# A change to a kernel

A Trainium2 kernel in raw Bass. Each change is traced through the code before it is run; then its result is given, and at the end why.

## The inputs

From the reference program:

~~~python
D_MODEL = 1024
BATCH = 1
SEQ = 512
DEPTH = 2
GRID_W = 64
CTX_LEN = 256
HEAD_DIM = 64
N_HEADS_A = 8
N_KV_A = 2
N_HEADS_B = 8
N_KV_B = 2
BRANCH_WIDTH = 512
CONV_K = 3
WINDOW = 128
Q_BLOCK = 128
N_BRANCH = 3
N_EXPERTS = 16
EXPERT_HIDDEN = 1024
CAPACITY_FACTOR = 2
ROPE_BASE = 10000.0
EPS = 1e-6
NEG_INF = -1e30
KV_A = N_KV_A * HEAD_DIM
KV_B = N_KV_B * HEAD_DIM
KV_END = 2 * KV_A + 2 * KV_B
OFF_QA = KV_END
OFF_QB = OFF_QA + N_HEADS_A * HEAD_DIM
OFF_CONV = OFF_QB + N_HEADS_B * HEAD_DIM
OFF_GATE = OFF_CONV + 3 * BRANCH_WIDTH
PROJ_WIDTH = OFF_GATE + N_BRANCH * D_MODEL
DEPTH_2 = 1
A_HEADS = D_MODEL // (2 * HEAD_DIM)
A_KV_HEADS = max(1, A_HEADS // 4)
A_WINDOW = 128
B_HEADS = D_MODEL // (2 * HEAD_DIM)
B_PATTERNS = ((128, 1), (512, 4), (2048, 16))
BLOCK = 128
ROPE_THETA = 10000.0
NEG = -1e30
A_WIDTH = A_HEADS * HEAD_DIM
A_KV_WIDTH = A_KV_HEADS * HEAD_DIM
B_WIDTH = B_HEADS * HEAD_DIM
MIX_WIDTH = A_WIDTH + B_WIDTH
IN_WIDTH = sum(IN_SPLITS)
def setup_inputs(seed=0):
    out = dict(first_inputs(seed))
    for name, value in second_inputs(seed + 1).items():
        if name != "x":
            out[name + "_2"] = value
    return out
def setup_inputs(seed=0):
    import zlib
    import numpy as np
    out = dict(_drawn_inputs(seed))
    spreads = {}
    factors = {'ctx': 3.119,
     'g_mix': 4.549,
     'g_ffn': 5.887,
     'qg_a': 8.0,
     'kg_a': 8.0,
     'qg_b': 8.0,
     'kg_b': 8.0,
     'sink_b': 8.0,
     'norm_gain_2': 2.706,
     'q_norm_a_2': 8.0,
     'k_norm_a_2': 8.0,
     'sinks_a_2': 8.0,
     'q_norm_b_2': 8.0,
     'k_norm_b_2': 8.0}
    for name, (base, spread) in spreads.items():
        noise = np.random.default_rng([zlib.crc32(name.encode()), seed]).standard_normal(out[name].shape)
        drawn = base * np.exp(spread * noise) if base else spread * noise
        out[name] = __import__('jax').numpy.asarray(drawn.astype(out[name].dtype))
    for name, factor in factors.items():
        out[name] = (out[name] * factor).astype(out[name].dtype)
    return out
~~~

## The kernel

This version passes the check below. Parts that the changes do not touch are left out, as marked.

~~~python
from contextlib import ExitStack
import numpy as np
import concourse.bass as bass
from concourse import mybir
F32 = mybir.dt.float32
ALU = mybir.AluOpType
ACT = mybir.ActivationFunctionType
AX = mybir.AxisListType
P = 128
D = 1024
KD = D // P
NX, NC = 512, 256
# ... lines 13 to 28 left out
PB_ADA, PG_MIX, PG_FFN, PCONV, PQK, PEXTRA = 0, 48, 56, 64, 76, 80
SH1, SC1, GT1, SH2, SC2, GT2 = (8 * j for j in range(6))
C_ID, C_PICK, C_ROT, C_HEAD, C_MASK, C_IOTA = 0, 128, 136, 264, 392, 392 + 7 * P
# ... lines 32 to 75 left out
        self.sem, self.at = sem, {k: n + 1 for n, k in enumerate(keys)}
        assert len(self.at) == len(keys)
def program(nc, x, c, ctx_in, c_ctx, w_ada, b_ada, g_mix, g_ffn, w_in, qg_a, kg_a, qg_b, kg_b, sink_b, conv_w,
            w_branch, w_out, w_router, w_e_gate, w_e_up, w_e_down, norm_gain_2, w_in_2, q_norm_a_2, k_norm_a_2,
            sinks_a_2, q_norm_b_2, k_norm_b_2, w_out_2, consts, out):
    with ExitStack() as stack:
        def sb(name, shape):
            return stack.enter_context(nc.sbuf_tensor(name, shape, F32))
        def sem(name):
            return stack.enter_context(nc.semaphore(name))
        ps = stack.enter_context(nc.psum_tensor("ps", [P, 8 * 512], F32))
# ... lines 87 to 118 left out
        idx = stack.enter_context(nc.sbuf_tensor("idx", [P, 12], mybir.dt.uint32))
# ... lines 120 to 124 left out
        ident = con[:, C_ID:C_ID + P]
# ... lines 126 to 148 left out
        mod3 = mod[:].rearrange("p l (k w) -> p l k w", w=2)
# ... lines 150 to 162 left out
        gathered = [[vbuf[:, 0:D], vbuf[:, D:2 * D], merged[:, 0:D]], [merged[:, 0:D], merged[:, D:2 * D]]]
# ... lines 164 to 181 left out
        xs_pair = [hT[:, n * 2 * KD * P:(n + 1) * 2 * KD * P].rearrange("p (k s) -> p k s", k=KD) for n in range(2)]
# ... lines 183 to 315 left out
        def with_modulation(l, jobs):
# ... lines 317 to 334 left out
            return order + [k for _, k in due]
# ... lines 336 to 382 left out
        STREAMS = [(0, "x"), (0, "c"), (1, "x")]
# ... lines 384 to 388 left out
        def event(name, keys):
            return Count(sem(name), keys)
# ... lines 391 to 396 left out
        acc_ready = event("squares_added", STREAMS)
        square_added = event("square_added", list(range(1, KD - 1)))
        lgT_ready = event("logits_copied", STREAMS)
        rtok_ready = event("token_scale_ready", STREAMS)
# ... lines 401 to 418 left out
        p_ready = event("exp_ready", [j + (a,) for j in of("E") for a in range(2)])
        sd_ready = event("sink_shifted", of("K"))
        sx_ready = event("sink_exp_ready", of("K"))
        rc_ready = event("row_sum_inverted", of("Q"))
        bank_jobs = [of("T", "R")[r::2] for r in range(2)]
        bank_of = {j: r for r in range(2) for j in bank_jobs[r]}
        tb_full = [event(f"turned_full{r}", bank_jobs[r]) for r in range(2)]
        tb_done = [event(f"turned_copied{r}", bank_jobs[r]) for r in range(2)]
        pv_done = event("values_summed", of("V"))
        oT_ready = event("outT_ready", of("O"))
        sig_ready = event("gate_sigmoid", of("gate", "silg"))
        gate_used = event("gate_used", of("branch", "silg"))
        ada_copied = event("modulation_copied", [j for j in of("adf") if j[3] == 3] + of("rsum"))
        ada_done = event("modulation_ready", of("adft", "adag"))
        acc_used = event("modulation_chunk_used", of("acc"))
        sil_sig = sem("cond_sigmoid")
        sil_ready = sem("cond_ready")
        aff_max, aff_exp = event("router_max", STREAMS), event("router_exp", STREAMS)
        aff_ready = event("router_softmax", STREAMS)
        picked, chosen_ready = event("tokens_picked", STREAMS), event("chosen_ready", STREAMS)
        tok_ready = event("tok_ready", of("tok"))
# ... lines 440 to 446 stand in the diff
        used, parts = [0] * 5, [0] * 5
        turn = [0]
        SIDE_BANK = [3072, 3584]
        HALF_ORDER = [("eg", 0), ("eu", 0), ("eg", 1), ("eu", 1), ("ed", 0), ("ed", 1)]
        def first_pieces(i):
            at = {}
            def put(u, *pieces):
                at.setdefault(u, []).extend(pieces)
            if i > 0:
                outs = [("out", i - 1, d) for d in range(KD)] + [("outc", i - 1, n) for n in range(4)]
                for n, p in enumerate(outs):
                    put(1 + n // 2, p)
            for k in range(4):
                put(9 + k, ("ht", i, k))
            if i + 1 < ROUNDS:
                put(16, ("in", i + 1, 0), ("ht", i, 4), ("ht", i, 5))
                put(17, ("ht", i, 6), ("in", i + 1, 1), ("ht", i, 7))
                for d in range(2, KD):
                    put(16 + d, ("in", i + 1, d))
            else:
                put(16, ("ht", i, 4), ("ht", i, 5))
# ... lines 468 to 474 left out
        for u in range(AHEAD):
            for part in range(2):
                FIRST_STEPS.append(("product", 0, "eg", 0, u, part))
# ... lines 478 to 482 left out
        for u in range(AHEAD):
            FIRST_STEPS.append(("product", 0, "eg", 0, u, "c"))
# ... lines 485 to 506 left out
        def first_copied(p):
            return {"in": first_in, "inc": first_in, "ht": first_turned, "out": first_added_out, "outc": first_added_out}[p[0]]
        def first_bank(p):
            return SIDE_BANK[FIRST_PIECES.index(p) % 2]
        def side_pieces(i):
            at = {}
            if i > 0:
                for d in range(KD):
                    at.setdefault(2 * d + 2, []).append(("out", i - 1, d))
            if i + 1 == ROUNDS:
                for d in range(6):
                    at[42 + d] = [("out", i, d, 0)]
            else:
                for d, r in enumerate((20, 22, 24, 26, 28, 30, 34, 38)):
                    at.setdefault(r, []).append(("in", i + 1, d))
            at.setdefault(28, []).append(("ht", i, 0))
            at.setdefault(37, []).append(("ht", i, 1))
            return at
        WEIGHT_ORDER = [("eg", 0), ("eu", 0), ("eg", 1), ("eu", 1), ("ed", 0), ("ed", 1)]
        PAIR_STEPS = []
        PAIR_STEPS += [("piece", ("in", 0, 0))]
        for i in range(ROUNDS):
# ... lines 529 to 534 stand in the diff
        PAIR_STEPS += [("piece", ("out", ROUNDS - 1, d, 0)) for d in (6, 7)]
        PAIR_STEPS += [("piece", ("out", ROUNDS - 1, d, 1)) for d in range(KD)]
        PIECES = [s[1] for s in PAIR_STEPS if s[0] == "piece" and s[1][0] != "ht"]
        pair_used = event("pair_chunk_used", [s[1:] for s in PAIR_STEPS if s[0] == "chunk"])
        piece_full = event("piece_full", PIECES)
        pair_turned = event("pair_hidden_turned", [s[1] for s in PAIR_STEPS if s[0] == "piece" and s[1][0] == "ht"])
        pair_copied = event("pair_hidden_copied", [("ht", i, p) for i in range(ROUNDS) for p in range(2)])
# ... lines 542 to 548 stand in the diff
            x, y = (0, 2048) if i % 2 == 0 else (2048, 0)
# ... lines 550 to 556 stand in the diff
        last_in = [None] * (RING + MORE)
        chunk_prev = []
        in_turn = []
        ring_count = [0]
        second_first = {}
        chunk_at = []
        chunk_end = []
        chunk_key = {}
        def second_place(r):
            if r in ONCE_AT:
                return RING + EARLY + LATE + ONCE_AT.index(r)
            if r == 0:
                in_turn.extend(range(RING, RING + EARLY))
                in_turn.extend((ring_count[0] + k) % RING for k in range(RING))
                in_turn.extend(range(RING + EARLY, RING + EARLY + LATE))
            in_turn.append(in_turn.pop(0))
            return in_turn[-1]
        def add_chunk(key, dmas, s=None):
            n = len(chunks)
            if s is None:
                s = ring_count[0] % RING
                ring_count[0] += 1
# ... lines 579 to 600 left out
        EXPERT_W = {"eg": w_e_gate, "eu": w_e_up, "ed": w_e_down}
# ... lines 602 to 616 left out
        def expert_loads(l, i, r, s):
            if l == 0:
                w, half, kk, pair = ROUND[0][r]
                return [(e, bass.AP(EXPERT_W[w].tensor, i * (D * FH) + ((2 * pair + e) * D + kk * 2 * P) * FH + half * 512,
# ... lines 621 to 623 left out
            if s == GAPS:
                return [(q, bass.AP(EXPERT_W[w].tensor, at + q // 2 * D * FH + q % 2 * 512, [[FH, P], [1, 512]])) for q in range(4)]
            if s in SPLIT:
                line = [[NC, 4], [1, NC]] if s == IN_XT else [[1, FH]]
                return [(e, bass.AP(EXPERT_W[w].tensor, at + e * D * FH, [[FH, P]] + line)) for e in range(2)]
            return [(0, bass.AP(EXPERT_W[w].tensor, at, [[FH, P], [D * FH, 2], [1, FH]]))]
# ... lines 630 to 767 left out
        def _(pe):
# ... lines 769 to 775 left out
            def keep_clock(b, n):
                for _ in range(n):
                    pe.matmul(ps[:, b:b + NX], ident, iota, start=True, stop=True)
# ... lines 779 to 815 left out
            def need(ev, key):
                pe.wait_ge(ev.sem, ev.at[key])
# ... lines 818 to 831 left out
            def run(j):
# ... lines 833 to 852 left out
                elif kind == "xt":
                    t, h = j[2:]
                    b = begin(j, SIDE)
                    for n in range(4):
                        mm = pe.transpose(ps[:, b + n * P:b + (n + 1) * P], xT[:, 4 * h + n, t * P:(t + 1) * P], ident)
# ... lines 858 to 932 left out
                elif kind == "pv":
# ... lines 934 to 936 left out
                    part(pe.transpose(ps[:, b:b + rows], prob[0:rows, l, 0:P], ident[0:rows, 0:rows]), j)
# ... lines 938 to 956 left out
                elif kind == "rb":
                    pe.wait_ge(s_router, 16 * (l + 1))
                    need(ada_done, ("adag", l, SH2 // 8))
                    b = begin(j)
                    for k in range(KD):
                        mm = pe.matmul(ps[0:E, b:b + 2], wr[:, k, :], mod3[:, l, SH2 + k, :], start=k == 0, stop=k == KD - 1)
# ... lines 963 to 989 left out
                elif kind == "lt":
# ... lines 991 to 993 left out
                    for t in range(t0, t1):
                        o = b + (t - t0) * E
                        mm = pe.transpose(ps[:, o:o + E], lgT[:, t * P:(t + 1) * P], ident[0:E, 0:E])
                    part(mm, j)
                elif kind == "tok":
                    t = j[2]
                    b = begin(j)
                    for k in range(KD):
                        mm = pe.transpose(ps[:, b + k * P:b + (k + 1) * P], xT[:, k, t * P:(t + 1) * P], ident)
                    part(mm, j)
                elif kind == "affT":
# ... lines 1005 to 1007 left out
                    for t in range(t0, t1):
                        o = b + (t - t0) * P
                        mm = pe.transpose(ps[0:GROUPS[j[2]] * E, o:o + P], copies[j[2]][:, t - t0].rearrange("p g e -> p (g e)"), ident)
# ... lines 1011 to 1030 left out
                elif kind == "S":
                    u = UNITS[l][j[2]]
                    q, k, _ = attn_bufs(l, u["br"])
# ... lines 1034 to 1043 left out
                elif kind == "T":
# ... lines 1045 to 1048 left out
                    for n, m in enumerate(range(2 * j[3], min(2 * j[3] + 2, len(u["tiles"])))):
                        for a in range(2):
                            o = b + (2 * n + a) * P
                            mm = pe.transpose(ps[:, o:o + P], scored(j[1], j[2], a, u)[:, m * P:(m + 1) * P], ident)
                    mm.then_inc(tb_full[bank_of[j]].sem, 1)
                elif kind == "R":
                    need(rc_ready, ("Q",) + j[1:])
                    b = begin_bank(j)
                    for g in range(4):
                        mm = pe.transpose(ps[:, b + g * P:b + (g + 1) * P], sq[:, g * P:(g + 1) * P], ident)
                    mm.then_inc(tb_full[bank_of[j]].sem, 1)
                elif kind == "V":
# ... lines 1061 to 1067 left out
                    if not late:
                        for r in range(2):
                            last = [t for t in bank_jobs[r] if t[0] == "T" and t[1] == l and t[2] // 2 == h]
                            if last:
                                need(tb_done[r], last[-1])
# ... lines 1073 to 1088 left out
            def experts_first():
                for slot in (HEAD_SUMS, SIDE):
                    pe.wait_ge(free[slot], used[slot])
                def piece(p):
# ... lines 1093 to 1099 left out
                    if kind == "in":
                        pe.wait_ge(rows_landed[0, "x"], 32 * (i + 1))
                        if i > 0:
                            pe.wait_ge(rows_landed[0, "c"], 16 * (i + 1))
                        for g in range(3 if i else 2):
                            mm = pe.transpose(ps[:, b + g * P:b + (g + 1) * P], gathered[0][g][:, n * P:(n + 1) * P], ident)
                    elif kind == "inc":
                        pe.wait_ge(rows_landed[0, "c"], 16)
                        for h in range(2):
                            d = 2 * n + h
                            mm = pe.transpose(ps[:, b + h * P:b + (h + 1) * P], gathered[0][2][:, d * P:(d + 1) * P], ident)
# ... lines 1111 to 1113 left out
                    elif kind == "ht":
                        pe.wait_ge(first_hidden.sem, first_hidden.at[i, n // 4])
                        for g in range(3):
                            mm = pe.transpose(ps[:, b + g * P:b + (g + 1) * P], hid[:, n // 4, g, n % 4 * P:(n % 4 + 1) * P], ident)
# ... lines 1118 to 1129 left out
                def set_clear(i, w, half):
                    if w == "eg" and half == 0 and i > 0:
# ... lines 1132 to 1134 left out
                    elif w == "eg" and half == 1:
# ... lines 1136 to 1140 left out
                for step in FIRST_STEPS:
# ... lines 1142 to 1144 left out
                    _, i, w, half, kk, sub = step
                    if step[1:] == (0, "eg", 0, 0, 0):
# ... lines 1147 to 1154 left out
                    if sub == 0:
                        last = ("ht", i, 2 * kk + 1) if w == "ed" else ("in", i, 2 * kk + 1)
                        need(first_copied(last), last)
# ... lines 1158 to 1179 left out
                for t in range(4):
                    mm = pe.matmul(ps[:, b + 2 * t:b + 2 * t + 2], h3[:, 0, t * P:(t + 1) * P], ones[:, 0:2], start=True, stop=True)
                part(mm, ("nsum", 1))
                b = begin(("norm", 1, "mix", 0))
                keep_clock(b, 1)
                need(factor_ready, 1)
                part(pe.matmul(ps[:, b:b + NX], ones[:, :], sq[:, 0:NX], start=True, stop=True), ("norm", 1, "mix", 0))
                for p in FIRST_PIECES[-2:]:
                    pe.wait_ge(first_added_out.sem, first_added_out.at[p])
            def experts_second():
                keep_clock(pair_bank("eg", 0, 0), 4)
                def piece(p):
                    kind, i, n = p[0:3]
                    if kind == "ht":
                        need(pair_hidden, (i, n))
                        b = pair_bank("ht", n, i)
                        for k in range(KD):
                            mm = pe.transpose(ps[:, b + k * P:b + (k + 1) * P], hid[:, n, k // 4, k % 4 * P:(k % 4 + 1) * P], ident)
                        mm.then_inc(pair_turned.sem, 1)
                        return
                    at = PIECES.index(p)
# ... lines 1201 to 1209 stand in the diff
                        need(pair_out, (i, pairs[-1]))
                        need(pair_weighted, i)
                        for g in pairs:
                            mm = pe.matmul(ps[:, b:b + NX], ye[:, g, n * P:(n + 1) * P], gTx[:, g, :], start=g == pairs[0], stop=g == pairs[-1])
                    mm.then_inc(piece_full.sem, 1)
                def bank_clear(i, w, pair):
                    if (w, pair) == ("eg", 0) and i > 0:
                        need(pair_in, ("in", i, KD - 1))
                    if (w, pair) in (("eg", 0), ("eu", 0)) and i > 0:
                        if w == "eg":
                            need(pair_copied, ("ht", i - 1, 1))
                        else:
                            need(pair_out, (i - 1, 0))
                    elif (w, pair) == ("eg", 1) and i > 0:
                        need(pair_out, (i - 1, 1))
                    elif (w, pair) == ("eu", 1):
                        need(pair_hidden, (i, 0))
                    elif w == "ed":
                        need(pair_copied, ("ht", i, pair))
                def first_raw(d):
                    if d == 0:
# ... lines 1231 to 1233 left out
                    need(hpre, (2, "mix", d, 0))
                    b = BANK[job[RAW[0]][0]]
                    mm = pe.matmul(ps[:, b:b + NX], ring3(slot)[:, d, 0:P], m3[:, d, 0:NX], start=d == 0, stop=d == KD - 1)
                    if d == KD - 1:
                        part(mm, RAW[0])
                        chunk_end[cn] = (full[job[RAW[0]][0]], job[RAW[0]][2])
                    b = BANK[job["norm", 2, "mix"][0]]
                    need(sq_ready, ("n", 2, "mix", d))
                    mm = pe.matmul(ps[:, b:b + NX], ones[:, :], h3[:, d, 0:NX], start=d == 0, stop=d == KD - 1)
                    if d == KD - 1:
                        part(mm, ("norm", 2, "mix"))
                for step in PAIR_STEPS:
                    if step[0] == "piece":
                        piece(step[1])
                        if step[1][0:2] == ("out", ROUNDS - 1) and step[1][3] and step[1][2] >= 3:
                            first_raw(step[1][2] - 3)
                        continue
                    _, i, w, pair, k = step
                    if k == 0:
                        bank_clear(i, w, pair)
                    b = pair_bank(w, pair, i)
# ... lines 1255 to 1262 stand in the diff
                            s0 = pair * P + e * CX
                            to = ps[e * CX:(e + 1) * CX, b + h * 512:b + (h + 1) * 512]
                            if slot == IN_XT:
                                to = to.rearrange("p (h f) -> p h f", h=2)
                            mm = pe.matmul(to, lhs[:, k, s0:s0 + CX], second_weights(slot, e, h),
                                           start=k == 0, stop=k == KD - 1, tile_position=(0, e * CX))
                    mm.then_inc(pair_used.sem, 1)
                    chunk_end[n] = (pair_used.sem, pair_used.at[step[1:]])
                for d in range(KD - 3, KD):
                    first_raw(d)
            pe.wait_ge(s_ident, 16)
            pe.wait_ge(s_cond, 32)
            b = begin(("cond", 0))
            part(pe.transpose(ps[:, b:b + 2 * KD], cond, ident[0:2 * KD, 0:2 * KD]), ("cond", 0))
            pe.wait_ge(s_x, 32)
            for d in range(KD):
                b = begin(("xT", d))
                for t in range(6):
                    mm = pe.transpose(ps[:, b + t * P:b + (t + 1) * P], tok[:, t, d * P:(d + 1) * P], ident)
                part(mm, ("xT", d))
            run(("pv", 0))
# ... lines 1284 to 1291 left out
            for j in PLAN[2][1:]:
                run(j)
        @block.sync
        def _(sp):
            def load(n):
                slot = chunk_at[n][0]
                if chunk_prev[n] is not None:
                    done, value = chunk_end[chunk_prev[n]]
                    sp.wait_ge(done, value)
                if n - LOOPC[0] in FIRST_PLACES:
                    done, value = chunk_end[LOOPC[0] - 1]
                    sp.wait_ge(done, value)
                elif second_first.get(slot) != n:
                    pass
                elif slot == IN_XT:
                    sp.wait_ge(hpre.sem, hpre.at[1, "mix", KD - 1, NX])
                elif slot == IN_KQ or slot == GAPS:
                    sp.wait_ge(acc_ready.sem, acc_ready.at[1, "x"])
                elif slot == MIDDLE - 1:
                    sp.wait_ge(xw_ready.sem, xw_ready.at["wout", 1, KD - 1, "x"])
                elif slot == MIDDLE:
# ... lines 1313 to 1319 stand in the diff
                    if len(at) == 2:
                        dst = expert_dst(at[0], slot, at[1])
                    else:
                        rows, k, ks, cs = at
                        dst = ring3(slot, k)[rows, ks, cs]
                    sp.dma_start(dst, src).then_inc(w_full[slot], 16)
            def write_rows(l, st, a, e):
                for t in range(a, e):
                    r = (t - TILES_OF[st][0]) * P
                    sp.wait_ge(tok_ready.sem, tok_ready.at["tok", l, t])
                    sp.dma_start(rows[l, st][r:r + P, :], token_rows[l][:, t, :]).then_inc(rows_written[l, st], 16)
            sp.dma_start(con[:, 0:C_ROT], consts[:, 0:C_ROT]).then_inc(s_ident, 16)
            sp.dma_start(tok[:, 0:4, :], x[0].rearrange("(t p) d -> p t d", p=P)).then_inc(s_x, 16)
            sp.dma_start(tok[:, 4:6, :], ctx_in[0].rearrange("(t p) d -> p t d", p=P)).then_inc(s_x, 16)
            for n in range(RING + 4):
                load(n)
            sp.dma_start(con[:, C_ROT:C_HELD], consts[:, C_ROT:C_HELD]).then_inc(s_const, 16)
            end = RING + 4
            for n in range(end, LOOPC[0] + 3):
                load(n)
            write_rows(0, "x", 0, 2)
            load(LOOPC[0] + 3)
# ... lines 1342 to 1351 left out
            for r in ONCE_AT[:later] + ONCE_AT[later + 1:]:
                load(LOOPC[1] + r)
            for n in range(LOOPC[1] + EARLY, len(chunks)):
                if second_first.get(MIDDLE - 1) == n:
                    load(LOOPC[1] + ONCE_AT[later])
                if second_first.get(MIDDLE) == n:
                    write_rows(1, "x", 0, 4)
                if n - LOOPC[1] not in ONCE_AT:
                    load(n)
            for j in of("wt"):
                m, t = j[2:]
                sp.wait_ge(out_added.sem, out_added.at[j])
                sp.dma_start(out[0, t * P:(t + 1) * P, m * CH:(m + 1) * CH], xtok[t][:, m, :]).then_inc(s_out, 16)
            sp.wait_ge(s_out, 16 * len(of("wt")))
        @block.gpsimd
        def _(pool):
            phases = [0]
            def meet():
                phases[0] += 1
                pool.sem_inc(s_phase, 1)
                pool.wait_ge(s_phase, 4 * phases[0])
            def fetch_rows(l, i, groups):
# ... lines 1374 to 1380 stand in the diff
                if l == 1:
                    pool.wait_ge(oT_ready.sem, oT_ready.at["O", 1, 2 * TILES[1] - 1])
                    pool.dma_start(con[:, C_COS:C_HELD], consts[:, C_COS2:C_END]).then_inc(s_rope2, 16)
                    pool.dma_start(con[:, C_MASK:C_MASK + 6 * P], consts[:, C_MASK2:C_COS2]).then_inc(s_rope2, 16)
                    meet()
                pool.wait_ge(rows_written[l, "x"], 64)
                pool.wait_ge(chosen_ready.sem, chosen_ready.at[l, "x"])
                fetch_rows(l, 0, (0, 1))
                if l == 0:
                    pool.wait_ge(rows_written[0, "c"], 32)
                    pool.wait_ge(chosen_ready.sem, chosen_ready.at[0, "c"])
                    fetch_rows(0, 0, (2,))
                    pool.wait_ge(first_full.sem, first_full.at["inc", 0, 3])
                    fetch_rows(0, 1, (0, 1, 2))
                    for i in range(2, ROUNDS):
                        pool.wait_ge(first_full.sem, first_full.at["in", i - 1, KD - 1])
                        fetch_rows(0, i, (0, 1, 2))
# ... lines 1398 to 1404 stand in the diff
                self.eng, self.step, self.n, self.phases = eng, step_sem, 0, 0
            def do(self, ins, ev=None, key=None):
                if ev is None:
                    self.n += 1
                    ins.then_inc(self.step, 1)
                    self.eng.wait_ge(self.step, self.n)
                else:
                    ins.then_inc(ev.sem, 1)
                    self.eng.wait_ge(ev.sem, ev.at[key])
            def need(self, ev, key):
                self.eng.wait_ge(ev.sem, ev.at[key])
            def read(self, key):
                slot, _, value = job[key]
                self.eng.wait_ge(full[slot], value)
                return BANK[slot]
            def release(self, key):
                self.eng.sem_inc(free[job[key][0]], 1)
            def meet(self):
                self.phases += 1
                self.eng.sem_inc(s_phase, 1)
                self.eng.wait_ge(s_phase, 4 * self.phases)
        @block.scalar
        def _(act):
            A = Engine(act, act_step)
            sc = nc.scalar
            def func(o, i, f, **kw):
                return sc.activation(o, i, f, **kw)
# ... lines 1432 to 1444 left out
            def root(to, key, w, n):
                b = A.read(key)
                A.do(func(to[:, 0:w], ps[:, b:b + w], ACT.Sqrt, bias=epsn[:, n == D:(n == D) + 1]), rms_ready, key)
                A.release(key)
            def norm(ph, w, parts):
# ... lines 1450 to 1453 left out
                for a, e in parts:
                    for d in range(KD):
                        A.need(hpre, ph + (d, a))
                        A.do(func(h3[:, d, a:e], h3[:, d, a:e], ACT.Identity, bias=mod3[:, l, SH1 + d, a // 512:a // 512 + 1],
                                  scale=amp4[:, l, 0, d, a // 512:a // 512 + 1]), h_ready, ph + (d, a))
            def into_second():
                A.need(amp_ready, (2, 0))
                for d in range(KD):
                    A.need(pair_added, ("out", ROUNDS - 1, d, 1))
                    A.do(func(m3[:, d, 0:NX], xT[:, d, 0:NX], ACT.Identity, bias=zero3[:, d, 0:1], scale=amp4[:, 2, 0, d, 0:1]),
# ... lines 1464 to 1467 left out
            def run(j):
# ... lines 1469 to 1475 left out
                elif kind == "nc":
                    key = ("norm", 1, "mix", NX)
                    b = A.read(key)
                    A.do(func(rs[:, NX:NT], ps[:, b:b + NC], ACT.Sqrt, bias=epsn[:, 1:2]), rms_ready, key)
# ... lines 1480 to 1529 left out
                elif kind == "ss":
# ... lines 1531 to 1537 left out
                    A.do(func(rtok[:, t0:t1], sums, ACT.Sqrt, bias=epsn[:, 1:2]), rms_ready, j)
# ... lines 1539 to 1543 left out
                elif kind == "tok":
# ... lines 1545 to 1547 left out
                    A.do(func(token_rows[l][:, t, :], ps[:, b:b + D], ACT.Identity, scale=rtok[:, t:t + 1]), tok_ready, j)
# ... lines 1549 to 1565 left out
                elif kind == "E":
                    u = UNITS[j[1]][j[2]]
                    for a in range(2):
                        A.need(s_ready, ("S",) + j[1:] + (a,))
                        A.do(func(scored(j[1], j[2], a, u), scored(j[1], j[2], a, u), ACT.Exp, bias=stats(nms, j[2] // 4, u, a), scale=-1.0,
# ... lines 1571 to 1593 left out
            def experts_first():
                def taken(p):
                    act.wait_ge(first_full.sem, first_full.at[p])
                    b = first_bank(p)
                    kind, i, n = p
                    if kind == "in":
                        for w_, (a, e) in enumerate(((0, 2 * P), (2 * P, 3 * P))[0:2 if i else 1]):
                            ins = func(xs3[:, n, a:e], ps[:, b + a:b + e], ACT.Identity, bias=mod3[:, 0, SH2 + n, w_:w_ + 1],
                                       scale=amp4[:, 0, 1, n, w_:w_ + 1])
                            if w_ or i == 0:
                                A.do(ins, first_in, p)
                            else:
                                A.do(ins)
                    elif kind == "inc":
                        for h in range(2):
                            d = 2 * n + h
                            ins = func(xs3[:, d, 2 * P:3 * P], ps[:, b + h * P:b + (h + 1) * P], ACT.Identity,
                                       bias=mod3[:, 0, SH2 + d, 1:2], scale=amp4[:, 0, 1, d, 1:2])
                            if h:
                                A.do(ins, first_in, p)
                            else:
                                A.do(ins)
                    else:
                        A.do(sc.copy(hidT[:, n, :], ps[:, b:b + 3 * P]), first_turned, p)
                def sigmoid(i, half):
                    act.wait_ge(first_used.sem, first_used.at[i, "eg", half, 3])
                    A.do(func(hid[:, half, 0:3, :], ps[:, SET[0]:SET[0] + 3 * 512].rearrange("p (g f) -> p g f", g=3), ACT.Sigmoid),
                         first_sig, (i, half))
                def squares(h, sides):
                    last = ROUNDS - 1
                    for a, e in sides:
                        for d in range(4 * h, 4 * h + 4):
                            p = ("out", last, d) if a == 0 else ("outc", last, d // 2)
# ... lines 1627 to 1632 left out
                for d in range(KD):
                    taken(("in", 0, d))
                for m in range(4):
                    taken(("inc", 0, m))
                for i in range(ROUNDS):
                    sigmoid(i, 0)
                    for k in range(3):
                        taken(("ht", i, k))
                    sigmoid(i, 1)
                    taken(("ht", i, 3))
                    if i + 1 < ROUNDS:
                        for p in (("in", i + 1, 0), ("ht", i, 4), ("ht", i, 5), ("ht", i, 6), ("in", i + 1, 1), ("ht", i, 7),
                                  ("in", i + 1, 2), ("in", i + 1, 3)):
                            taken(p)
                        output(i, 0)
                        for d in range(4, KD):
                            taken(("in", i + 1, d))
                    else:
                        for k in range(4, KD):
                            taken(("ht", i, k))
                        output(i, 0)
                        squares(0, halves(NT))
                    output(i, 1)
                A.do(func(tmpc[:, 0:1], epsn[:, 1:2], ACT.Sqrt))
                squares(1, [(0, NX)])
                b = A.read(("nsum", 1))
                A.do(func(rtok[:, 0:4], ps[:, b:b + 8].rearrange("p (t z) -> p t z", z=2)[:, :, 0], ACT.Sqrt, bias=epsn[:, 1:2]),
                     rms_ready, ("norm", 1, "mix", 0))
                A.release(("nsum", 1))
                squares(1, [(NX, NT)])
            def experts_second():
# ... lines 1664 to 1671 stand in the diff
                    if i > 0:
                        A.need(pair_turned, ("ht", i - 1, pair))
                    b = pair_bank("eg", pair, i)
                    A.do(func(hid[:, pair, 0:2, :], ps[:, b:b + D].rearrange("p (g f) -> p g f", g=2), ACT.Sigmoid), pair_sig, (i, pair))
                def turned(i, pair):
                    A.need(pair_turned, ("ht", i, pair))
                    if i > 0:
                        A.need(pair_used, (i - 1, "ed", pair, KD - 1))
                    b = pair_bank("ht", pair, i)
                    A.do(sc.copy(hid_pair[:, :, pair * P:(pair + 1) * P], ps[:, b:b + D].rearrange("p (k s) -> p k s", k=KD)),
                         pair_copied, ("ht", i, pair))
                def output(i, pair):
                    A.need(pair_used, (i, "ed", pair, KD - 1))
                    if i > 0:
                        A.need(piece_full, ("out", i - 1, KD - 1))
                    b = pair_bank("ed", pair, i)
                    A.do(sc.copy(ye[:, pair, :], ps[:, b:b + D]), pair_out, (i, pair))
                for d in range(KD):
# ... lines 1690 to 1695 stand in the diff
                    sigmoid(i, 1)
                    for p in ins[2:4]:
                        taken(p)
                    for p in ins[4:5]:
                        taken(p)
                    turned(i, 0)
                    for p in ins[5:7]:
                        taken(p)
                    turned(i, 1)
                    for p in ins[7:]:
                        taken(p)
                    output(i, 0)
                    output(i, 1)
            for j in FIRST:
                run(j)
            for l in range(DEPTH):
                norm((l, "mix"), NT, halves(NT)[0:2 - l])
                for j in PLAN[l]:
                    run(j)
                if l == 1:
                    A.meet()
# ... lines 1717 to 1721 left out
        def _(dve):
# ... lines 1723 to 1775 left out
            def modulation_group(j):
                l, g = j[1:]
                b = V.read(j)
                bias = pv[:, l, PB_ADA + 8 * g:PB_ADA + 8 * (g + 1)].rearrange("p (r h) -> p r h", h=2)
                for w in range(2):
                    ins = v.tensor_tensor(mod3[:, l, 8 * g:8 * (g + 1), w].rearrange("p (r h) -> p r h", h=2),
                                          ps[:, b + 8 * w:b + 8 * (w + 1)].rearrange("p (h r) -> p r h", h=2), bias, ALU.add)
# ... lines 1783 to 1787 left out
                for m, (sc_, gain_at) in enumerate(((SC1, PG_MIX), (SC2, PG_FFN))):
                    if 8 * g == sc_:
                        gain = pv[:, l, gain_at:gain_at + KD].unsqueeze(2).broadcast_to([P, KD, 2])
                        V.do(v.scalar_tensor_tensor(amp4[:, l, m], mod3[:, l, sc_:sc_ + KD, :], 1.0, gain, ALU.add, ALU.mult))
                        V.do(v.tensor_scalar(amp4[:, l, m], amp4[:, l, m], D ** 0.5, None, ALU.mult), amp_ready, (l, m))
            def modulation_first(j):
                g = j[2]
                b = V.read(j)
                for h in range(2):
                    bias = pv[:, 0, PB_ADA + 8 * g + h:PB_ADA + 8 * (g + 1):2].unsqueeze(2).broadcast_to([P, 4, 2])
                    ins = v.tensor_tensor(mod3[:, 0, 8 * g + h:8 * (g + 1):2, :],
                                          ps[:, b + 8 * h:b + 8 * (h + 1)].rearrange("p (r w) -> p r w", w=2), bias, ALU.add)
# ... lines 1800 to 1804 left out
                if g == 1:
                    gain = pv[:, 0, PG_MIX:PG_MIX + KD].unsqueeze(2).broadcast_to([P, KD, 2])
                    V.do(v.scalar_tensor_tensor(amp4[:, 0, 0], mod3[:, 0, SC1:SC1 + KD, :], 1.0, gain, ALU.add, ALU.mult))
# ... lines 1808 to 1811 left out
            def run(j):
# ... lines 1813 to 1833 left out
                elif kind == "pv":
                    params(1)
                    V.do(v.tensor_reduce(of_group[:, :], ident.rearrange("p (g e) -> p g e", e=E), AX.X, ALU.add))
                    V.do(v.tensor_reduce(of_expert[:, :], ident.rearrange("p (g e) -> p e g", e=E), AX.X, ALU.add))
# ... lines 1838 to 1907 left out
                elif kind == "rb":
# ... lines 1909 to 1918 left out
                    V.do(v.tensor_scalar(diag[:, 0, :], ident[0:E, 0:E], bcol[:, 0:1], None, ALU.mult))
                    V.do(v.tensor_scalar(diag[:, 1, :], ident[0:E, 0:E], bcol[:, 1:2], None, ALU.mult), diag_ready, j)
# ... lines 1921 to 1938 left out
                elif kind == "wout":
# ... lines 1940 to 1942 left out
                    V.do(v.scalar_tensor_tensor(xT[:, d, a:e], ps[:, b:b + e - a], mod3[:, l, GT1 + d, a // 512:a // 512 + 1],
# ... lines 1944 to 2058 left out
            def choose(l, st, b):
# ... lines 2060 to 2067 left out
                V.do(v.tensor_copy(idx[:, lo:lo + n], chosen[:, 0, lo:lo + n]), chosen_ready, (l, st))
# ... lines 2069 to 2086 left out
            def experts_first():
                def added(p):
# ... lines 2089 to 2091 left out
                    if kind == "out":
                        V.do(v.scalar_tensor_tensor(xT[:, n, 0:NX], ps[:, b:b + NX], mod3[:, 0, GT2 + n, 0:1], xT[:, n, 0:NX],
                                                    ALU.mult, ALU.add), first_added_out, p)
                        return
                    for d in (2 * n, 2 * n + 1):
                        o = b + d % 2 * NC
                        ins = v.scalar_tensor_tensor(xT[:, d, NX:NT], ps[:, o:o + NC], mod3[:, 0, GT2 + d, 1:2], xT[:, d, NX:NT],
# ... lines 2099 to 2103 left out
                def hidden(i, half, w):
                    g = hid[:, half, 0:3, :]
                    at = SET[0 if w == "eg" else 1]
                    banks = ps[:, at:at + 3 * 512].rearrange("p (g f) -> p g f", g=3)
                    if w == "eg":
# ... lines 2109 to 2116 left out
                for i in range(ROUNDS):
# ... lines 2118 to 2122 left out
                    hidden(i, 0, "eg")
# ... lines 2124 to 2127 left out
                    hidden(i, 1, "eg")
                    hidden(i, 1, "eu")
                last = ROUNDS - 1
# ... lines 2131 to 2138 left out
                for p in [("out", last, d) for d in range(4)] + [("outc", last, n) for n in range(2)]:
# ... lines 2140 to 2143 left out
                for d in range(4, KD):
                    added(("out", last, d))
# ... lines 2146 to 2148 left out
                added(("outc", last, 2))
                V.need(rms_ready, ("norm", 1, "mix", 0))
                V.do(v.reciprocal(rtok[:, 0:4], rtok[:, 0:4]))
                V.do(v.tensor_tensor(sq[:, 0:NX].rearrange("p (t f) -> p t f", f=P), ident.unsqueeze(1).broadcast_to([P, 4, P]),
                                     rtok[:, 0:4].unsqueeze(2).broadcast_to([P, 4, P]), ALU.mult), factor_ready, 1)
                added(("outc", last, 3))
# ... lines 2155 to 2160 left out
            def experts_second():
                def added(i, d, *pair):
                    p = ("out", i, d) + pair
                    V.need(piece_full, p)
                    b = SIDE_BANK[PIECES.index(p) % 2]
                    V.do(v.scalar_tensor_tensor(xT[:, d, 0:NX], ps[:, b:b + NX], mod3[:, 1, GT2 + d, 0:1], xT[:, d, 0:NX],
                                                ALU.mult, ALU.add), pair_added, p)
                def hidden(i, pair, w):
                    g = hid[:, pair, 0:2, :]
                    b = pair_bank(w, pair, i)
                    if w == "eg":
# ... lines 2172 to 2175 left out
                    if w == "eg":
# ... lines 2177 to 2179 left out
                for i in range(ROUNDS):
# ... lines 2181 to 2183 left out
                    hidden(i, 0, "eg")
# ... lines 2185 to 2191 left out
                    hidden(i, 1, "eg")
# ... lines 2193 to 2225 left out
~~~

## The check

Each version is built for the chip and then run in the instruction-level simulator with its race detector on. The run must end, and the outputs must be finite and agree with the reference within bounds. A version can fail by a data race, a semaphore race, a deadlock, NaN or inf, wrong values, a read of memory that it has not written, or a refusal by the build. The simulator fills memory that was never written with NaN and refuses most reads of bytes that still belong to an earlier tile.

## Change 1, to the kernel above

~~~diff
--- before.py
+++ after.py
@@ -440,7 +440,7 @@
         TILES_OF = {"x": (0, NX // P), "c": (NX // P, NT // P)}
         SPAN = {"x": (0, NX), "c": (NX, NT)}
         rows_written = {(l, st): sem(f"rows_written{l}{st}") for l, st in STREAMS}
-        rows_landed = {(l, st): sem(f"rows_landed{l}{st}") for l, st in STREAMS}
+        rows_landed = {(l, st): sem(f"rows_landed{l}{st}") for l, st in ((0, "x"), (0, "c"), (1, 0), (1, 1))}
         xt_ready, out_added = event("x_in_token_order", of("xt")), event("out_added", of("wt"))
         ROUNDS = E // QUAD
         job = {}
@@ -529,6 +529,7 @@
             pieces_at = side_pieces(i)
             if i == 0:
                 pieces_at.update({d - 1: [("in", 0, d)] for d in range(1, KD)})
+                pieces_at.update({d + 8: [("inb", 0, d)] for d in range(KD)})
             for r in range(len(WEIGHT_ORDER) * KD):
                 PAIR_STEPS += [("piece", p) for p in pieces_at.get(r, [])]
                 PAIR_STEPS.append(("chunk", i) + WEIGHT_ORDER[r // KD] + (r % KD,))
@@ -542,7 +543,7 @@
         pair_sig = event("pair_gate_sigmoid", [(i, p) for i in range(ROUNDS) for p in range(2)])
         pair_hidden = event("pair_hidden", [(i, p) for i in range(ROUNDS) for p in range(2)])
         pair_out = event("pair_out_copied", [(i, p) for i in range(ROUNDS) for p in range(2)])
-        pair_in = event("pair_in_copied", [p for p in PIECES if p[0] == "in"])
+        pair_in = event("pair_in_copied", [p for p in PIECES if p[0] in ("in", "inb")])
         pair_added = event("pair_out_added", [p for p in PIECES if p[0] == "out"])
         pair_weighted = event("pair_gates_placed", list(range(ROUNDS)))
         def pair_bank(w, pair, i):
@@ -550,7 +551,7 @@
             return {("eg", 0): x, ("eu", 0): 1024, ("eg", 1): y, ("eu", 1): x, ("ht", 0): 1024, ("ed", 0): 1024,
                     ("ht", 1): y, ("ed", 1): x}[w, pair]
         def evacuated(p):
-            return {"out": pair_added, "in": pair_in}[p[0]]
+            return {"out": pair_added, "in": pair_in, "inb": pair_in}[p[0]]
         LOOPC = {}
         chunks = []
         landed = [0] * (RING + MORE)
@@ -1201,9 +1202,15 @@
                     b = SIDE_BANK[at % 2]
                     if at >= 2:
                         need(evacuated(PIECES[at - 2]), PIECES[at - 2])
-                    if kind == "in":
-                        pe.wait_ge(rows_landed[1, "x"], 32 * (i + 1))
+                    if kind == "in" and i == 0:
+                        pe.wait_ge(rows_landed[1, 0], 16)
+                        mm = pe.transpose(ps[:, b:b + P], gathered[1][0][:, n * P:(n + 1) * P], ident)
+                    elif kind == "inb":
+                        pe.wait_ge(rows_landed[1, 1], 16)
+                        mm = pe.transpose(ps[:, b:b + P], gathered[1][1][:, n * P:(n + 1) * P], ident)
+                    elif kind == "in":
                         for g in range(2):
+                            pe.wait_ge(rows_landed[1, g], 16 * (i + 1))
                             mm = pe.transpose(ps[:, b + g * P:b + (g + 1) * P], gathered[1][g][:, n * P:(n + 1) * P], ident)
                     else:
                         pairs = (0, 1) if len(p) == 3 else p[3:4]
@@ -1255,8 +1262,8 @@
                     n = LOOPC[1] + i * RLEN + ROUND[1].index((w, pair, k))
                     slot, value = chunk_at[n]
                     pe.wait_ge(w_full[slot], value)
-                    if (i, w, pair) == (0, "eg", 0):
-                        need(pair_in, ("in", 0, k))
+                    if i == 0 and w == "eg":
+                        need(pair_in, (("in", "inb")[pair], 0, k))
                     lhs = hid_pair if w == "ed" else xs_pair[i % 2]
                     for h in range(2):
                         for e in range(2):
@@ -1313,7 +1320,8 @@
                     sp.wait_ge(rows_written[1, "x"], 64)
                 elif MIDDLE < slot <= SCRATCH:
                     sp.wait_ge(chosen_ready.sem, chosen_ready.at[1, "x"])
-                    sp.wait_ge(rows_landed[1, "x"], 32)
+                    for g in range(2):
+                        sp.wait_ge(rows_landed[1, g], 16)
                 elif slot >= RING:
                     sp.wait_ge(gate_used.sem, gate_used.at["branch", 1, 1, KD - 1])
                 for at, src in chunks[n]:
@@ -1374,7 +1382,7 @@
                 for g in groups:
                     m = 2 * i + g if g < 2 else 8 + i
                     pool.indirect_dma_start(gathered[l][g], None, rows[l, "xxc"[g]],
-                                            bass.IndirectOffsetOnAxis(idx[:, m:m + 1], 0)).then_inc(rows_landed[l, "xxc"[g]], 16)
+                                            bass.IndirectOffsetOnAxis(idx[:, m:m + 1], 0)).then_inc(rows_landed[l, g if l else "xxc"[g]], 16)
             load_params(pool, 1)
             pool.dma_start(wr[:, :, :], w_router[0].rearrange("(k p) e -> p k e", p=P)).then_inc(s_router, 16)
             for l in range(DEPTH):
@@ -1398,7 +1406,8 @@
                     pool.dma_start(wr[:, :, :], w_router[1].rearrange("(k p) e -> p k e", p=P)).then_inc(s_router, 16)
                 else:
                     for i in range(1, ROUNDS):
-                        pool.wait_ge(piece_full.sem, piece_full.at["in", i - 1, KD - 1])
+                        last = ("in" if i > 1 else "inb", i - 1, KD - 1)
+                        pool.wait_ge(piece_full.sem, piece_full.at[last])
                         fetch_rows(1, i, (0, 1))
         class Engine:
             def __init__(self, eng, step_sem):
@@ -1664,8 +1673,9 @@
                 def taken(p):
                     A.need(piece_full, p)
                     b = SIDE_BANK[PIECES.index(p) % 2]
-                    _, i, n = p
-                    A.do(func(xs_pair[i % 2][:, n, :], ps[:, b:b + 2 * P], ACT.Identity, bias=mod3[:, 1, SH2 + n, 0:1],
+                    kind, i, n = p
+                    a, e = (0, 2 * P) if i else (0, P) if kind == "in" else (P, 2 * P)
+                    A.do(func(xs_pair[i % 2][:, n, a:e], ps[:, b:b + e - a], ACT.Identity, bias=mod3[:, 1, SH2 + n, 0:1],
                               scale=amp4[:, 1, 1, n, 0:1]), pair_in, p)
                 def sigmoid(i, pair):
                     A.need(pair_used, (i, "eg", pair, KD - 1))
@@ -1690,6 +1700,8 @@
                     taken(("in", 0, d))
                 for i in range(ROUNDS):
                     sigmoid(i, 0)
+                    for d in range(KD if i == 0 else 0):
+                        taken(("inb", 0, d))
                     ins = [("in", i + 1, d) for d in range(KD)] if i + 1 < ROUNDS else []
                     for p in ins[0:2]:
                         taken(p)
~~~

### Trace

1. Hunks in order.
   - `rows_landed` keys become (0,"x"), (0,"c"), (1,0), (1,1): four semaphores instead of three.
   - `pieces_at` for round 0 gains ("inb",0,d) at r = 8..15.
   - `pair_in` counts "in" and "inb"; `evacuated` maps "inb" to `pair_in`.
   - PE `piece`: round 0 splits into "in" (gathered[1][0]) and "inb" (gathered[1][1]), each 128 PSUM columns of a side bank; later rounds wait per group.
   - PE chunk: round 0 "eg" waits on `pair_in` for both pairs.
   - SP load for MIDDLE < slot <= SCRATCH waits for both new semaphores at 16.
   - Pool `fetch_rows` increments by g when l is 1; its wait for round 1 becomes ("inb",0,7).
   - ACT `taken` takes a column range; the round loop takes the "inb" pieces after `sigmoid(0, 0)`.

2. Keys. `fetch_rows(1, i, (0, 1))` evaluates `rows_landed[l, g if l else "xxc"[g]]` to (1,0) and (1,1). For l = 0 it gives "x","x","c", as `experts_first` waits with 32*(i+1) and 16*(i+1). `rows[l, "xxc"[g]]` is untouched. All printed uses of the old (1,"x") entry are rewritten. A use in an unprinted line would be a KeyError, but none is visible. One more semaphore is allocated; the Trainium skill's overview gives 256 per core, and the total here cannot be formed from the printed lines.

3. Do dictionary updates drop a piece? E = 16 experts in four rounds if QUAD is 4. `side_pieces(0)` fills 20,22,24,26,28,30,34,38 with ("in",1,d), and 28 and 37 with "ht". Updates cover 0..6 and 8..15. No key collides, so nothing is overwritten. PIECES is therefore in(0,0..7) at indices 0..7, inb(0,0..7) at 8..15, in(1,0) at 16, and so on. The shift is 8, an even number, so the side-bank parity of all later pieces stays as it was, and every user computes it from PIECES anyway.

4. PE first trips. in(0,0), index 0, bank 3072: waits rows_landed[1,0] >= 16, transposes `gathered[1][0][:, 0:128]` into ps[3072:3200]. in(0,1) uses 3584. in(0,2) waits for `pair_in` of in(0,0). Each writes 128 columns, and ACT with i = 0, kind "in" gets (a,e) = (0,128) and reads ps[b:b+128]. So no unwritten PSUM half is read. Destination is xs_pair[0][:, n, 0:128].

5. PE middle trips, r = 8..15. inb(0,0), index 8, bank 3072: needs PIECES[6] = in(0,6), which ACT takes before `sigmoid(0, 0)`. inb(0,1) needs in(0,7), likewise. inb(0,2) at r = 10 needs inb(0,0) taken. ACT takes that after `sigmoid(0, 0)`, which needs pair_used for (0,"eg",0,7), issued at r = 7. Of the pieces, that chunk needs in(0,7) only. Can this close a cycle? PE has issued r = 7 before reaching r = 10, and the sigmoid has no `pair_turned` wait at i = 0. The chain runs forward and ends.

6. Columns read. The lhs is `lhs[:, k, s0:s0 + CX]` with s0 = pair*P + e*CX. CX is 2 * 512 // 16 = 64, so its output rows e*CX:(e+1)*CX with two e values fit 128 rows: pair 0 reads columns 0..127, pair 1 reads 128..255. Order is eg0 (r 0..7), eu0 (8..15), eg1 (16..23), eu1 (24..31). eg0 and eu0 touch only the half that "in" wrote; eg0 waits ("in",0,k) for each k, and eu0 follows it on PE. eg1 waits ("inb",0,k) before reading columns 128..255, and ACT writes (P, 2P) there. eu1 follows eg1 in PE order, after those same waits. ed reads hid_pair. The index `("in","inb")[pair]` agrees with WEIGHT_ORDER, whose second item is passed as pair.

7. Event order. `pair_in` values run in 1..8, inb 9..16, in(1,0) 17. ACT order is in(0,*) before the loop, then sigmoid(0,0), then inb(0,0..7), then `ins[0:2]`. These match the counts, so `A.do(..., pair_in, p)` waits for exactly its own increment. `piece_full` is incremented by PE in PIECES order; "ht" uses `pair_turned`. The counts agree there as well.

8. Later trips. in(1,0) at r = 20, index 16, needs inb(0,6); in(1,1) needs inb(0,7); both are taken before sigmoid(0,1). in(1,2) at r = 24 needs in(1,0), taken in `ins[0:2]` before sigmoid(0,1), whose eg1 chunk is at r = 23. in(1,4) at r = 28 needs in(1,2), which ACT takes after sigmoid(0,1). None of these waits looks backward. For the last round `ins` is empty, and the added loop has range 0 for i > 0.

9. Gather buffer reuse. Round 1's gather overwrites merged[:, 0:D] and merged[:, D:2D]. Pool waits piece_full for inb(0,7), the 16th piece. PE matmuls complete in program order per the Trainium skill's TensorE page, so all reads of both halves have completed. For i = 2 the key is ("in",1,7), for i = 3 ("in",2,7); both exist. A stale "in",0 key would have left inb reads exposed, but `"in" if i > 1 else "inb"` selects correctly.

10. Semaphore race on the DMA counts. The skill's DMA page warns that two DMAs in flight on one semaphore can fill each other's count. Here (1,0) carries 16 per round, and round 1's DMA is issued only after PE waited for 16 on (1,0) and on (1,1), through piece_full to Pool. So no second DMA on either semaphore is in flight before the first is complete. Rounds 2 and 3 wait 32 then 48 the same way. SP's two waits at 16 can be met only by first gathers, since later ones begin afterwards. Splitting the sum also makes the single-group wait sound: a shared count of 16 could have mixed two gathers, separate ones cannot.

11. Overlays. SP slots with MIDDLE < slot <= SCRATCH keep the requirement that both gathers landed. xs_pair[0]'s upper half is now written later than before; xs_pair[1] is a disjoint range of hT. Does anything load into xs_pair[0] between? No printed line does; the slot-to-buffer map is left out.

12. Engines and banks. Transposes are f32 to f32 PSUM of 128 by 128, and ACT reads PSUM at 4-byte addresses. ACT reads banks 6 and 7 while PE writes the other one, guarded by the PIECES[at-2] need. eg1 writes banks 4 and 5, eu0 banks 2 and 3, and sigmoid(0,0) reads banks 0 and 1. eu1 returns to 0 after pair_hidden (0,0). No collision arises.

13. Weighing. The riskiest new access is eg1's read of xs_pair[0] columns 128..255, closed by `need(pair_in, (("in", "inb")[pair], 0, k))`. Next is the overwrite of gathered[1][1], closed by Pool's wait on ("inb",0,7). Residual doubt sits in unprinted uses of `rows_landed[1, "x"]` and in the semaphore total. The forecast is a pass.

Verdict before the run: it passes the check (chance of passing: 91 in 100).

### Result

The version passed the check. It also gave the right result on a Trainium2 chip.

## Why change 1 passed

A near version failed with a semaphore race:

~~~text
SemaphoreRace: PE (I-7586) waits for semaphore $195 rows_landed1x >= 16, which can be met by Pool (I-11695) (incremented it to 16) and also by Pool (I-11698) (incremented it to 32): on hardware the wait may pass after either.
~~~

From that version to this one:

~~~diff
--- before.py
+++ after.py
@@ -441,5 +441,5 @@
         SPAN = {"x": (0, NX), "c": (NX, NT)}
         rows_written = {(l, st): sem(f"rows_written{l}{st}") for l, st in STREAMS}
-        rows_landed = {(l, st): sem(f"rows_landed{l}{st}") for l, st in STREAMS}
+        rows_landed = {(l, st): sem(f"rows_landed{l}{st}") for l, st in ((0, "x"), (0, "c"), (1, 0), (1, 1))}
         xt_ready, out_added = event("x_in_token_order", of("xt")), event("out_added", of("wt"))
         ROUNDS = E // QUAD
@@ -1204,12 +1204,12 @@
                         need(evacuated(PIECES[at - 2]), PIECES[at - 2])
                     if kind == "in" and i == 0:
-                        pe.wait_ge(rows_landed[1, "x"], 16)
+                        pe.wait_ge(rows_landed[1, 0], 16)
                         mm = pe.transpose(ps[:, b:b + P], gathered[1][0][:, n * P:(n + 1) * P], ident)
                     elif kind == "inb":
-                        pe.wait_ge(rows_landed[1, "x"], 32)
+                        pe.wait_ge(rows_landed[1, 1], 16)
                         mm = pe.transpose(ps[:, b:b + P], gathered[1][1][:, n * P:(n + 1) * P], ident)
                     elif kind == "in":
-                        pe.wait_ge(rows_landed[1, "x"], 32 * (i + 1))
                         for g in range(2):
+                            pe.wait_ge(rows_landed[1, g], 16 * (i + 1))
                             mm = pe.transpose(ps[:, b + g * P:b + (g + 1) * P], gathered[1][g][:, n * P:(n + 1) * P], ident)
                     else:
@@ -1321,5 +1321,6 @@
                 elif MIDDLE < slot <= SCRATCH:
                     sp.wait_ge(chosen_ready.sem, chosen_ready.at[1, "x"])
-                    sp.wait_ge(rows_landed[1, "x"], 32)
+                    for g in range(2):
+                        sp.wait_ge(rows_landed[1, g], 16)
                 elif slot >= RING:
                     sp.wait_ge(gate_used.sem, gate_used.at["branch", 1, 1, KD - 1])
@@ -1382,5 +1383,5 @@
                     m = 2 * i + g if g < 2 else 8 + i
                     pool.indirect_dma_start(gathered[l][g], None, rows[l, "xxc"[g]],
-                                            bass.IndirectOffsetOnAxis(idx[:, m:m + 1], 0)).then_inc(rows_landed[l, "xxc"[g]], 16)
+                                            bass.IndirectOffsetOnAxis(idx[:, m:m + 1], 0)).then_inc(rows_landed[l, g if l else "xxc"[g]], 16)
             load_params(pool, 1)
             pool.dma_start(wr[:, :, :], w_router[0].rearrange("(k p) e -> p k e", p=P)).then_inc(s_router, 16)
~~~

The fragile place is round 0, which now starts on one gathered group before the other. `fetch_rows(1, 0, (0, 1))` issues two indirect DMAs with no wait between them, and PE must know which has landed.

The near version counted both on `rows_landed[1, "x"]`, and the "in" piece waited for 16. The message says that wait can be met by Pool (I-11695), which took the count to 16, or by Pool (I-11698), which took it to 32. The Trainium skill's DMA page gives the rule: the 16 engines finish independently, so two DMAs in flight on one semaphore can fill each other's count. A count of 16 then does not prove that `gathered[1][0]` is complete.

Here `then_inc(rows_landed[l, g if l else "xxc"[g]], 16)` gives each group its own semaphore, and the pieces wait on `rows_landed[1, 0]` and `rows_landed[1, 1]`. Only the first gather of a group can bring its semaphore to 16, because Pool issues round 1's gathers after `piece_full` for ("inb", 0, KD - 1), which follows both PE waits.

The original kernel shared one semaphore safely, since its round 0 wait was `32 * (i + 1)`, the full sum of both gathers. The reads of the second half are held by `need(pair_in, (("in", "inb")[pair], 0, k))`.

The trace in hindsight. The forecast was right. Step 10 decided it: it found the shared-count hazard and the separation that removes it, and step 9 supplied the order between rounds. One number in step 10 is false as written: "Rounds 2 and 3 wait 32 then 48". PE waits `16 * (i + 1)`, so round 2 waits for 48 and round 3 for 64; 32 and 48 are the waits of rounds 1 and 2, which guard the issue of the gathers for rounds 2 and 3. The conclusion stands.

Step 2 left open an unprinted use of the old key and the semaphore total, and step 11 left open the slot map. The pass settles the first two, and for the third shows no fault in the simulated run. Step 3 took QUAD as 4, which is not printed.

To carry over. When a consumer's wait on several DMAs is split so that it starts after the first, check that the first DMA has its own semaphore, or that each later increment of a shared one is ordered after the wait or after the increments that the wait counts. A partial value of a count shared by DMAs in flight does not say which one landed.
